# A change to a kernel

A Trainium2 kernel in Tile. Each change is traced through the code before it is run; then its result is given, and at the end why.

## The inputs

From the reference program:

~~~python
D_MODEL = 1024
BATCH = 1
SEQ = 256
DEPTH = 1
ATTN_HEADS = 8
ATTN_KV_HEADS = 2
ATTN_HEAD_DIM = 128
IDX_HEADS = 4
IDX_HEAD_DIM = 64
TOPK_MAX = 256
Q_BLOCK = 128
ROPE_THETA = 500000.0
ROPE_FRACTION = 4
SSD_EXPAND = 2
SSD_D_INNER = SSD_EXPAND * D_MODEL
SSD_HEAD_DIM = 64
SSD_HEADS = SSD_D_INNER // SSD_HEAD_DIM
SSD_GROUPS = 4
SSD_STATE = 128
SSD_CONV = 4
SSD_CHUNK = 128
SSD_CONV_CH = SSD_D_INNER + 2 * SSD_GROUPS * SSD_STATE
MEM_LEN = 256
MEM_HEADS = 4
MEM_HEAD_DIM = D_MODEL // MEM_HEADS
PEER_HEADS = 8
PEER_N_KEYS = 128
PEER_N_EXPERTS = PEER_N_KEYS * PEER_N_KEYS
PEER_KEY_DIM = 128
PEER_TOPK = 16
PEER_TOKEN_BLOCK = 128
N_BRANCHES = 2
EPS = 1e-6
IN_SPLIT_SIZES = (
    ATTN_HEADS * ATTN_HEAD_DIM,
    ATTN_KV_HEADS * ATTN_HEAD_DIM,
    ATTN_KV_HEADS * ATTN_HEAD_DIM,
    IDX_HEADS * IDX_HEAD_DIM,
    IDX_HEAD_DIM,
    IDX_HEADS,
    SSD_D_INNER,
    SSD_CONV_CH,
    SSD_HEADS,
    N_BRANCHES * D_MODEL,
)
GRID_W = 64
CTX_LEN = 256
def setup_inputs(seed=0):
    out = dict(first_inputs(seed))
    for name, value in second_inputs(seed + 1).items():
        if name != "x":
            out[name + "_2"] = value
    return out
def setup_inputs(seed=0):
    import zlib
    import numpy as np
    out = dict(_drawn_inputs(seed))
    spreads = {}
    factors = {'d_skip': 4.212,
     'ssd_norm_g': 3.249,
     'norm_cross_g': 7.531,
     'norm_mem_g': 6.914,
     'norm_ffn_g': 21.568,
     'norm_final_g': 7.733,
     'ctx_2': 47.303,
     'c_ctx_2': 30.348,
     'hg_norm_2': 11.442,
     'sgu_norm_g_2': 9.429,
     'sgu_norm_b_2': 50.197,
     'b_spatial_2': 10.561,
     'conv_b_2': 35.52,
     'norm_ffn_2': 5.251}
    for name, (base, spread) in spreads.items():
        noise = np.random.default_rng([zlib.crc32(name.encode()), seed]).standard_normal(out[name].shape)
        drawn = base * np.exp(spread * noise) if base else spread * noise
        out[name] = __import__('jax').numpy.asarray(drawn.astype(out[name].dtype))
    for name, factor in factors.items():
        out[name] = (out[name] * factor).astype(out[name].dtype)
    return out
~~~

## The kernel

This version passes the check below. Parts that the changes do not touch are left out, as marked.

~~~python
from contextlib import ExitStack
import concourse.bass as bass
import concourse.tile as tile
from concourse import mybir
from concourse._compat import with_exitstack
F32 = mybir.dt.float32
F32R = mybir.dt.float32r
BF = mybir.dt.bfloat16
I32 = mybir.dt.int32
U32 = mybir.dt.uint32
AF = mybir.ActivationFunctionType
ALU = mybir.AluOpType
AX = mybir.AxisListType
PSUM = bass.MemoryType.PSUM
EPS = 1e-6
# ... lines 16 to 18 left out
VEC = {}
_o = 0
for _n, _w in (
    ("norm_mix_g", 8), ("conv_w", 96), ("conv_b", 24), ("ssd_norm_g", 16), ("norm_cross_g", 8),
    ("norm_mem_g", 8), ("norm_ffn_g", 8), ("c_2", 8), ("c_ctx_2", 8), ("b_ada_2", 48),
    ("norm_mix_2", 8), ("norm_ffn_2", 8), ("hg_norm_2", 4), ("conv_w_2", 198), ("conv_b_2", 22),
    ("b_spatial_2", 4),
):
    VEC[_n] = (_o, _w)
    _o += _w
NVEC = _o
VEC_A = (0, VEC["norm_ffn_2"][0])
VEC_C = (VEC["norm_mix_2"][0], NVEC)
ROW = {}
_o = 0
for _n, _w in (
    ("dt_bias", 32), ("a_log", 32), ("d_skip", 32), ("inv", 24), ("norm_final_g", 1024),
    ("norm_final_2", 1024), ("sgu_norm_g_2", 512), ("sgu_norm_b_2", 512),
):
    ROW[_n] = (_o, _w)
    _o += _w
# ... lines 40 to 46 stand in the diff
    V, S, G, PE = nc.vector, nc.scalar, nc.gpsimd, nc.tensor
    KC = 8
    def dump(name, ap):
        if dbg is not None and name in dbg:
            if ap.dtype != dbg[name].dtype:
                ap = ap.bitcast(dbg[name].dtype)
            nc.sync.dma_start(dbg[name], ap)
    const = ctx.enter_context(tc.tile_pool(name="const", bufs=1))
# ... lines 55 to 67 stand in the diff
        return tmp[0].tile(list(shape), dt, name=name, tag=name, bufs=bufs)
    def PM(name="pm"):
        return mm.tile([128, 512], F32, name=name, tag="mm")
    def PT(name="pt"):
        return tp.tile([128, 512], F32, name=name, tag="tp")
    ident = const.tile([128, 128], F32, name="ident")
    nc.sync.dma_start(ident, I["ident"])
    nhalf = const.tile([128, 8], F32, name="nhalf")
    V.memset(nhalf, -0.5)
    env = {}
    def cs(o):
        return env["cst"][:, o:o + 128]
    def vc(n):
        o, w = VEC[n]
        return env["vec"][:, o - env["v0"]:o - env["v0"] + w]
    def load_consts(pool, rng):
        env["cst"] = pool.tile([128, NCST], F32, name="cst", tag="cst", bufs=1)
        env["vec"] = pool.tile([128, rng[1] - rng[0]], F32, name="vec", tag="vec", bufs=1)
        env["v0"] = rng[0]
        nc.sync.dma_start(env["vec"], I["vec"][:, rng[0]:rng[1]])
        nc.sync.dma_start(env["cst"], I["cst"])
    def row(n):
        o, w = ROW[n]
        return I["rows"][0:1, o:o + w].to_broadcast([128, w])
# ... lines 92 to 104 left out
    def raw_load(src, shape):
        r = stream.tile(list(shape), F32, name="raw", tag="raw", bufs=3)
        nc.sync.dma_start(r, src)
        return r
# ... lines 109 to 111 left out
        for kq in range(KQ):
# ... lines 113 to 116 left out
    def proj_t(wd, x, evac):
        n = wd.shape[3]
        pb = [PM(), PM()]
        for k, wh, wl, nk in wchunks(wd):
            hi, lo = x(k)
            for t in range(2):
                o = pb[t][:, 0:n]
                ts = slice(t * 128, t * 128 + 128)
                PE.matmul(o, hi[:, ts], wh, start=k == 0, stop=False)
                PE.matmul(o, hi[:, ts], wl, start=False, stop=False)
                PE.matmul(o, lo[:, ts], wh, start=False, stop=k == nk - 1)
        for t in range(2):
            evac(t, pb[t][:, 0:n])
    def mm_f(wd, x, pool):
        pb = [pool(), pool()]
        for k, wh, wl, nk in wchunks(wd):
            hi, lo = x(k)
            for b in range(4):
                o = pb[b // 2][:, (b % 2) * 256:(b % 2) * 256 + 256]
                ns = slice(b * 128, b * 128 + 128)
                PE.matmul(o, wh[:, ns], hi, start=k == 0 and b % 2 == 0, stop=False)
                PE.matmul(o, wh[:, ns], lo, start=False, stop=False)
                PE.matmul(o, wl[:, ns], hi, start=False, stop=k == nk - 1 and b % 2 == 1)
        return [q.rearrange("p (b t) -> p b t", b=2) for q in pb]
    def proj_f(wd, x, evac):
        for i, q in enumerate(mm_f(wd, x, PM)):
            evac(i, q)
# ... lines 144 to 150 stand in the diff
        for i, ps in enumerate(parts):
            for j, p in enumerate(ps):
# ... lines 153 to 164 stand in the diff
            t = PT()
            tv = t.rearrange("p (b t) -> p b t", b=2)
            for j in range(2):
                for tt in range(2):
                    PE.transpose(tv[:, j, tt * 128:tt * 128 + 128], src(tt, 2 * kp + j), ident)
            for j in range(2):
                k = 2 * kp + j
                g = gain(k) if gain is not None else None
                if g is None:
                    S.copy(hi(k), tv[:, j])
                    V.tensor_sub(lo(k), tv[:, j], hi(k))
                elif bias is None:
                    S.activation(hi(k), tv[:, j], AF.Identity, scale=g)
                    V.scalar_tensor_tensor(lo(k), tv[:, j], g, hi(k).bitcast(F32),
                                           op0=ALU.mult, op1=ALU.subtract)
                else:
                    y = T1()
                    V.tensor_scalar(y, tv[:, j], g, bias(k), op0=ALU.mult, op1=ALU.add)
                    S.copy(hi(k), y)
                    V.tensor_sub(lo(k), y, hi(k))
    def norm_fm(src, pool, tags, gain, bias=None, name=""):
        rs = rstd([[src[:, t]] for t in range(2)], 1024, name)
        xn = []
        for t in range(2):
            x = T4("xn")
            V.tensor_scalar(x, src[:, t], rs[:, t:t + 1], None, op0=ALU.mult)
            xn.append(x)
        hi = pool.tile([128, 8, 256], F32R, name=tags[0], tag=tags[0])
        lo = pool.tile([128, 8, 256], F32R, name=tags[1], tag=tags[1])
        to_fm(lambda tt, k: xn[tt][:, k * 128:k * 128 + 128], lambda k: hi[:, k], lambda k: lo[:, k],
              8, gain, bias)
        return hi, lo
    def softmax(lg, n, w, nm="sx"):
        mx = SM([128, n], nm + "m", bufs=3)
        sm = SM([128, n], nm + "s", bufs=3)
        V.tensor_reduce(mx, lg, axis=AX.X, op=ALU.max, negate=True)
        for i in range(n):
            S.activation(lg[:, i], lg[:, i], AF.Exp, bias=mx[:, i:i + 1], accum_out=sm[:, i:i + 1])
# ... lines 203 to 214 stand in the diff
        tmp[0] = pa.enter_context(tc.tile_pool(name="tA", bufs=2))
        A = pa.enter_context(tc.tile_pool(name="A", bufs=1))
        def B8(name, shape=(128, 8, 256), dt=F32):
            return A.tile(list(shape), dt, name=name, tag="b8", bufs=11)
        h = A.tile([128, 2, 1024], F32, name="h")
        xr = I["x"].rearrange("o (t p) d -> p (o t) d", p=128)
        for t in range(2):
            nc.sync.dma_start(h[:, t], xr[:, t])
        load_consts(A, VEC_A)
        rowA = A.tile([128, 120], F32, name="rowA")
        nc.sync.dma_start(rowA, I["rows"][0:1, 0:120].to_broadcast([128, 120]))
        posi = A.tile([128, 2], I32, name="posi")
        nc.sync.dma_start(posi, I["positions"].rearrange("o (t p) -> p (o t)", p=128),
                          allow_slow_non_contiguous=True)
        cmask = A.tile([128, 2, 256], F32, name="cmask")
        nc.sync.dma_start(cmask, I["cmask"])
        dtb, alog, dsk, inv = rowA[:, 0:32], rowA[:, 32:64], rowA[:, 64:96], rowA[:, 96:120]
        xt = norm_fm(h, xf, ("xhi", "xlo"), lambda k: vc("norm_mix_g")[:, k:k + 1])
        xa = pair(xt)
        dump("xhi", xt[0])
        posf = A.tile([128, 2], F32, name="posf")
        V.tensor_copy(posf, posi)
        ang = A.tile([128, 2, 24], F32, name="ang")
# ... lines 238 to 243 left out
        V.tensor_scalar(kk_, ang, 0.15915494309189535, magic, op0=ALU.mult, op1=ALU.add)
# ... lines 245 to 282 left out
        iw = A.tile([128, 2, 4], F32, name="iw")
# ... lines 284 to 319 left out
        for hp in range(4):
            kv = hp // 2
            pts = []
            for t in range(2):
# ... lines 324 to 331 left out
                V.scalar_tensor_tensor(lv, pv[:, :, 0:sw], 128.0 ** -0.5,
                                       msk[:, t, None, 0:sw].to_broadcast([128, 2, sw]),
                                       op0=ALU.mult, op1=ALU.add)
                softmax(lv, 2, sw)
                pt = PT()
                for j in range(2):
                    for s in range(t + 1):
                        c = (j * (t + 1) + s) * 128
                        PE.transpose(pt[:, c:c + 128], lv[:, j, s * 128:s * 128 + 128], ident)
                st = T2("pT")
                S.copy(st[:, 0:2 * sw], pt[:, 0:2 * sw])
                pts.append(st)
# ... lines 344 to 350 left out
                    PE.matmul(o[:, 128:256], vv(s), pts[1][:, c:c + 128], start=s == 0, stop=s == 1)
            ov = po.rearrange("p (b t) -> p b t", b=2)
            S.copy(ah[:, 2 * hp:2 * hp + 2], ov)
            V.tensor_sub(al[:, 2 * hp:2 * hp + 2], ov, ah[:, 2 * hp:2 * hp + 2])
        dump("ah", ah)
        if stop == "attn":
# ... lines 357 to 385 stand in the diff
        def conv_evac(g):
            dst = T4("cv").rearrange("p (b t) -> p b t", b=4) if g < 4 else bc[:, (g - 4) * 4:(g - 4) * 4 + 4]
            def f(i, p):
                for j in range(2):
                    b = g * 4 + i * 2 + j
                    o = dst[:, i * 2 + j]
                    S.activation(o, p[:, j], AF.Identity, scale=cw[:, b, 3:4], bias=cb[:, b:b + 1])
                    for w in range(3):
                        sh = 3 - w
                        V.scalar_tensor_tensor(o[:, sh:], p[:, j, 0:256 - sh], cw[:, b, w:w + 1], o[:, sh:],
# ... lines 396 to 402 stand in the diff
                        for j in range(4):
                            PE.transpose(q[:, j * 128:j * 128 + 128], dst[:, j, t * 128:t * 128 + 128], ident)
                        V.tensor_copy(xs[t][:, g * 512:g * 512 + 512], q)
                elif g == 4:
                    q = PT()
                    for j in range(4):
                        PE.transpose(q[:, j * 128:j * 128 + 128], dst[:, j, 0:128], ident)
                    V.tensor_copy(bmt, q)
            return f
        for g in (4, 5, 0, 1, 2, 3):
            proj_f(I["w_in"][3 + g], xa, conv_evac(g))
            ada()
        dump("xs0", xs[0])
        dump("bc", bc)
        dt = A.tile([128, 2, 32], F32, name="dt")
        adt = A.tile([128, 2, 32], F32, name="adt")
        eg = A.tile([128, 2, 32], F32, name="eg")
        ax = A.tile([128, 2, 32], F32, name="ax")
        za = A.tile([128, 2, 32], F32, name="za")
        zb = A.tile([128, 2, 32], F32, name="zb")
        def b2(a):
            return a[:, None, :].to_broadcast([128, 2, 32])
        V.tensor_tensor(dt, small[:, :, 324:356], b2(dtb), op=ALU.add)
        V.scalar_tensor_tensor(ax, dt, -1.0, dt, op0=ALU.mult, op1=ALU.max)
        S.activation(ax, ax, AF.Exp, scale=-1.0)
        V.tensor_scalar(za, ax, 2.0, None, op0=ALU.add)
        V.reciprocal(za, za)
        V.tensor_tensor(za, ax, za, op=ALU.mult)
        V.tensor_tensor(zb, za, za, op=ALU.mult)
# ... lines 432 to 435 left out
        V.tensor_tensor(ax, ax, za, op=ALU.mult)
        V.tensor_scalar(dt, dt, 0.0, None, op0=ALU.max)
        V.scalar_tensor_tensor(dt, ax, 2.0, dt, op0=ALU.mult, op1=ALU.add)
# ... lines 439 to 453 left out
        for c in range(2):
# ... lines 455 to 472 left out
            for g in range(4):
                u = T4("u").rearrange("p (h l) -> p h l", h=8)
                V.tensor_tensor(u, cs(C_LE)[:, None, :].to_broadcast([128, 8, 128]),
                                adt[:, c, g * 8:g * 8 + 8, None].to_broadcast([128, 8, 128]), op=ALU.mult)
                for hf in range(2):
                    q = PT()
                    uh = u[:, hf * 4:hf * 4 + 4]
                    PE.matmul(q, cs(C_GT), uh, start=True, stop=True)
                    S.activation(uh, q.rearrange("p (h l) -> p h l", h=4), AF.Exp)
                V.tensor_tensor(u, u, cbm[:, None, g * 128:g * 128 + 128].to_broadcast([128, 8, 128]), op=ALU.mult)
                y = PT()
                for j in range(8):
                    hh = g * 8 + j
                    PE.matmul(y[:, j * 64:j * 64 + 64], u[:, j], xd[:, hh * 64:hh * 64 + 64],
                              start=True, stop=True)
                xg = xs[c][:, g * 512:g * 512 + 512]
                V.tensor_tensor(xg, xg, y, op=ALU.add)
                if c == 1:
                    q = PT()
                    PE.matmul(q, bc[:, 4 + g, 128:256], st[:, g * 512:g * 512 + 512], start=True, stop=True)
                    yo = T2("yo")
                    V.tensor_tensor(xv(yo), xv(q), eg[:, 1, g * 8:g * 8 + 8, None].to_broadcast([128, 8, 64]),
                                    op=ALU.mult)
                    V.tensor_tensor(xg, xg, yo, op=ALU.add)
        dump("y1", xs[1])
        z = [B8(f"z{t}", (128, 2048)) for t in range(2)]
# ... lines 499 to 505 stand in the diff
            ada()
        mk = B8("mk")
        mv = B8("mv", (128, 2, 1024))
        with ExitStack() as pmem:
            mt = B8("mt", (128, 2, 1024))
            mr = I["mem"].rearrange("o (t p) d -> p (o t) d", p=128)
            nc.sync.dma_start(mt, mr)
            rs = rstd([[mt[:, t]] for t in range(2)], 1024, "mem")
            for t in range(2):
                V.tensor_scalar(mt[:, t], mt[:, t], rs[:, t:t + 1], None, op0=ALU.mult)
            mh, ml = B8("mh", dt=F32R), B8("ml", dt=F32R)
            to_fm(lambda tt, k: mt[:, tt, k * 128:k * 128 + 128], lambda k: mh[:, k], lambda k: ml[:, k], 8,
                  lambda k: vc("norm_mem_g")[:, k:k + 1])
            xm = pair((mh, ml))
            for g in range(2):
                proj_f(I["w_cross_kv"][g], xm,
                       lambda i, p, g=g: S.copy(mk[:, g * 4 + i * 2:g * 4 + i * 2 + 2], p))
            for g in range(2):
                proj_t(I["w_cross_kv"][2 + g], xm,
                       lambda t, p, g=g: S.copy(mv[:, t, g * 512:g * 512 + 512], p))
                ada()
        gc = A.tile([128, 8], F32, name="gc")
        V.scalar_tensor_tensor(gc, adaf[:, 8:16, 1], 1.0, vc("norm_mix_2"), op0=ALU.add, op1=ALU.mult)
        ct = B8("ct", (128, 2, 1024))
        nc.sync.dma_start(ct, I["ctx"].rearrange("o (t p) d -> p (o t) d", p=128))
        rs = rstd([[ct[:, t]] for t in range(2)], 1024, "ctx")
        for t in range(2):
            V.tensor_scalar(ct[:, t], ct[:, t], rs[:, t:t + 1], None, op0=ALU.mult)
# ... lines 534 to 565 stand in the diff
        yl = [B8(f"yl{i}", dt=F32R) for i in range(2)]
        to_fm(lambda tt, k: xs[tt][:, k * 128:k * 128 + 128], lambda k: yh[k // 8][:, k % 8],
              lambda k: yl[k // 8][:, k % 8], 16, lambda k: vc("ssd_norm_g")[:, k:k + 1])
        dump("yh0", yh[0])
# ... lines 570 to 586 stand in the diff
            g1 = T4("g1").rearrange("p (b t) -> p b t", b=4)
            proj_f(I["w_in"][15 + g], xa, lambda i, p: gate(i, p, g1))
            proj_f(I["w_ssd_branch"][g], lambda k: (yh[k // 8][:, k % 8], yl[k // 8][:, k % 8]),
                   lambda i, p: br1(i, p, g1))
        def add_h(g):
            def f(t, p):
                hs = h[:, t, g * 512:g * 512 + 512]
                V.tensor_tensor(hs, hs, p, op=ALU.add)
            return f
        for g in range(2):
            proj_t(I["w_out"][g], pair((gh, gl)), add_h(g))
        dump("h1", h)
        xt = norm_fm(h, xf, ("xhi", "xlo"), lambda k: vc("norm_cross_g")[:, k:k + 1])
        qx = B8("qx")
        for g in range(2):
            proj_f(I["w_cross_q"][g], pair(xt),
                   lambda i, p, g=g: S.copy(qx[:, g * 4 + i * 2:g * 4 + i * 2 + 2], p))
        oh, ol = B8("oh", dt=F32R), B8("ol", dt=F32R)
        for hh in range(4):
            pT = T4("pT").rearrange("p (m t) -> p m t", m=2)[:, :, 0:256]
            p = PT()
            pv = p.rearrange("p (t m) -> p t m", t=2)
            for t in range(2):
                for j in range(2):
                    PE.matmul(pv[:, t], qx[:, 2 * hh + j, t * 128:t * 128 + 128], mk[:, 2 * hh + j],
# ... lines 612 to 639 left out
    with ExitStack() as pp:
# ... lines 641 to 721 left out
                    cf_ = R.tile([128, 8, 16], BF, name="cf", bufs=1)
# ... lines 723 to 788 left out
        for n, bp in enumerate(order):
# ... lines 790 to 793 left out
            for i in range(2):
# ... lines 795 to 802 left out
                S.copy(ah_, w)
                V.tensor_sub(al_, w, ah_)
                st_, sp_ = n == 0 and i == 0, n == 63 and i == 1
                for hf in range(2):
                    vh, vl = split(r[:, i, hf * 512:hf * 512 + 512], [128, 512])
                    for t in range(2):
                        ts = slice(t * 128, t * 128 + 128)
                        o = yb[t * 2 + hf]
# ... lines 811 to 816 left out
    tmp[0] = ctx.enter_context(tc.tile_pool(name="tC", bufs=2))
    C = ctx.enter_context(tc.tile_pool(name="C", bufs=1))
    def K1(shape, name, bufs=1, dt=F32):
        return C.tile(list(shape), dt, name=name, tag=name, bufs=bufs)
    h0 = K1([128, 2, 512], "h0")
    nc.sync.dma_start(h0, h0d)
    dump("h0", h0)
    load_consts(C, VEC_C)
    x2 = K1([128, 2, 1024], "x2")
# ... lines 826 to 833 stand in the diff
        for hf in range(2):
            xs_ = x2[:, t, hf * 512:hf * 512 + 512]
            V.tensor_tensor(xs_, xs_, yb[t * 2 + hf], op=ALU.add)
    rs = rstd([[x2[:, t]] for t in range(2)], 1024, "fin")
    for t in range(2):
        V.scalar_tensor_tensor(x2[:, t], x2[:, t], rs[:, t:t + 1], nfg, op0=ALU.mult, op1=ALU.mult)
    dump("x2", x2)
    if stop == "B":
        return
    gm1 = K1([128, 8], "gm1")
# ... lines 844 to 976 stand in the diff
        def b4(a):
            return a[:, :, None].to_broadcast([128, 4, 128])
        mu = SM([128, 4], "mu")
        V.tensor_reduce(mu, wv, axis=AX.X, op=ALU.add)
        V.tensor_scalar(mu, mu, 1.0 / 128, None, op0=ALU.mult)
        V.tensor_tensor(wv, wv, b4(mu), op=ALU.subtract)
        q2 = T2("q2")
        V.tensor_tensor(q2, w, w, op=ALU.mult)
        r4 = SM([128, 4], "r4")
        V.tensor_reduce(r4, heads(q2), axis=AX.X, op=ALU.add)
        V.tensor_scalar(r4, r4, 1.0 / 128, EPS, op0=ALU.mult, op1=ALU.add)
        G.tensor_tensor(r4, r4, nhalf[:, 0:4], op=ALU.pow)
        V.tensor_tensor(wv, wv, b4(r4), op=ALU.mult)
        V.tensor_tensor(w, w, sgr[:, 0:512], op=ALU.mult)
        V.tensor_tensor(w, w, sgr[:, 512:1024], op=ALU.add)
        p = PT()
        for hh in range(4):
            hs = slice(hh * 128, hh * 128 + 128)
            PE.matmul(p[:, hs], ws[:, hh], vg[:, t, hs], start=True, stop=True)
        for hh in range(4):
# ... lines 997 to 1002 stand in the diff
    to_fm(lambda tt, k: mix[:, tt, k * 128:k * 128 + 128], lambda k: mh[:, k], lambda k: ml[:, k], 8,
          lambda k: vc("hg_norm_2")[:, k:k + 1] if k < 4 else None)
    def add_x2(t, g, p, gate):
        s_ = T2("gx")
        fs = slice(g * 512, g * 512 + 512)
        V.tensor_tensor(s_, p, gate[:, fs], op=ALU.mult)
        V.tensor_tensor(x2[:, t, fs], x2[:, t, fs], s_, op=ALU.add)
    for g in range(2):
        proj_t(I["w_out_2"][g], pair((mh, ml)), lambda t, p, g=g: add_x2(t, g, p, gb[0]))
# ... lines 1012 to 1014 left out
    xt = norm_fm(x2, xf, ("xhi", "xlo"), lambda k: gm2[:, k:k + 1], lambda k: adaf[:, 24 + k, 0:1])
    cw2, cb2 = vc("conv_w_2").rearrange("p (b w) -> p b w", w=9), vc("conv_b_2")
# ... lines 1017 to 1019 left out
    def up(g):
        wd = raw_load(I["w_down"][g], [128, 2, 1024])
        def f(i, p):
            b = 2 * g + i
            gs_ = K1([128, 256], "gs_", bufs=3)
            ac = K1([128, 256], "ac", bufs=3)
            S.copy(gs_, p[:, 1])
# ... lines 1027 to 1063 left out
        for hf in range(2):
            add_x2(t, hf, dn[t * 2 + hf], gb[1])
    rs = rstd([[x2[:, t]] for t in range(2)], 1024, "out")
# ... lines 1067 to 1073 left out
def layout(inputs):
# ... lines 1075 to 1084 left out
    for k in ("w_attn_branch", "w_ssd_branch", "w_out", "w_cross_q", "w_cross_kv", "w_cross_out", "w_peer_q",
              "w_ada_2", "w_in_2", "w_out_2"):
        r[k] = _blk(a[k][0])
    r["sub_keys"] = np.ascontiguousarray(a["peer_sub_keys"][0].transpose(3, 0, 1, 2).reshape(128, 2048))
    r["peer_u"] = np.ascontiguousarray(a["peer_u"][0].reshape(128, 64, 2, 8, 128).transpose(1, 4, 2, 3, 0))
    r["peer_v"] = np.ascontiguousarray(a["peer_v"][0].reshape(128, 64, 2, 1024).transpose(1, 0, 2, 3))
    wu = a["w_up_2"][0].reshape(1024, 2, 22, 128).transpose(0, 2, 1, 3).reshape(1024, 5632)
    r["w_up"] = _blk(wu)
    r["w_down"] = np.ascontiguousarray(a["w_down_2"][0].reshape(11, 2, 128, 1024).transpose(0, 2, 1, 3))
    r["w_spatial"] = np.ascontiguousarray(a["w_spatial_2"][0].transpose(2, 0, 1))
    r["ctx"] = np.ascontiguousarray(a["ctx_2"])
    def fm(v):
        return v.reshape(-1, 128).T
    parts = {k: fm(a[k].reshape(-1)) for k in VEC if k not in ("conv_w", "conv_w_2", "b_spatial_2")}
    parts["conv_w"] = a["conv_w"][0, :, 0].reshape(4, 24, 128).transpose(2, 1, 0).reshape(128, 96)
    parts["conv_w_2"] = a["conv_w_2"][0].reshape(9, 22, 128).transpose(2, 1, 0).reshape(128, 198)
    parts["b_spatial_2"] = a["b_spatial_2"][0].T
    r["vec"] = np.ascontiguousarray(np.concatenate([parts[k] for k in VEC], axis=1))
    inv = np.concatenate([np.float32(500000.0) ** (np.float32(-2.0) * np.arange(n, dtype=np.float32) / np.float32(2 * n))
                          for n in (16, 8)]).astype(np.float32)
    rows = {k: a[k].reshape(-1) for k in ROW if k != "inv"}
    rows["inv"] = inv
    r["rows"] = np.ascontiguousarray(np.concatenate([rows[k] for k in ROW])[None])
    i = np.arange(128)
    one = [i[:, None] > i, i[:, None] <= i, i[:, None] >= i, i[:, None] < i, np.ones((128, 128))]
# ... lines 1110 to 1125 stand in the diff
    return r
def kernel(**inputs):
    import numpy as _np
    import concourse.bacc as _bacc
    from concourse.bass_utils import run_bass_kernel_spmd as _run
    nc = _bacc.Bacc("TRN2", target_bir_lowering=False, num_devices=1)
    arrays = layout(inputs)
    aps = {n: nc.dram_tensor(n, a.shape, mybir.dt.from_np(a.dtype), kind="ExternalInput").ap()
# ... lines 1134 to 1139 left out
~~~

## The check

Each version is built for the chip and then run in the instruction-level simulator with its race detector on. The run must end, and the outputs must be finite and agree with the reference within bounds. A version can fail by a data race, a semaphore race, a deadlock, NaN or inf, wrong values, a read of memory that it has not written, or a refusal by the build. The simulator fills memory that was never written with NaN and refuses most reads of bytes that still belong to an earlier tile. Tile gives a tile its slot at its first write; tiles of one tag take their slots in the order in which the code first writes them, while other ready work may be reordered; a deadlock over slots is found when the kernel is built.

## Change 1, to the kernel above

~~~diff
--- before.py
+++ after.py
@@ -40,7 +40,7 @@
 NROW = _o
 C_GT, C_LE, C_GE, C_LT, C_ONE = (i * 128 for i in range(5))
 NCST = 5 * 128
-LEVELS = (64, 32, 16, 8, 4, 2, 1)
+LEVELS = (1, 2, 4, 8, 16, 32, 64)
 @with_exitstack
 def block_kernel(ctx, tc, I, out, dbg=None, stop=None):
     nc = tc.nc
@@ -55,13 +55,15 @@
     stream = ctx.enter_context(tc.tile_pool(name="stream", bufs=2))
     xf = ctx.enter_context(tc.tile_pool(name="xf", bufs=1))
     tmp = [None]
+    t2b = [5]
+    t4b = [3]
     mm = ctx.enter_context(tc.tile_pool(name="mm", bufs=4, space=PSUM))
     tp = ctx.enter_context(tc.tile_pool(name="tp", bufs=4, space=PSUM))
     dram = ctx.enter_context(tc.tile_pool(name="dram", bufs=1, space=bass.MemoryType.DRAM))
-    def T4(name="t4", dt=F32):
-        return tmp[0].tile([128, 1024], dt, name=name, tag="t4", bufs=2)
+    def T4(name="t4", dt=F32, shape=(128, 1024)):
+        return tmp[0].tile(list(shape), dt, name=name, tag="t4", bufs=t4b[0])
     def T2(name="t2", dt=F32, shape=(128, 512)):
-        return tmp[0].tile(list(shape), dt, name=name, tag="t2", bufs=3)
+        return tmp[0].tile(list(shape), dt, name=name, tag="t2", bufs=t2b[0])
     def T1(name="t1", dt=F32, shape=(128, 256)):
         return tmp[0].tile(list(shape), dt, name=name, tag="t1", bufs=3)
     def SM(shape, name, dt=F32, bufs=2):
@@ -144,7 +146,7 @@
     def pair(t):
         hi, lo = t
         return lambda k: (hi[:, k], lo[:, k])
-    def rstd(parts, width, name):
+    def rstd(parts, width, name, half=False):
         n = len(parts)
         m = len(parts[0])
         ss = SM([128, n, m], "ss" + name)
@@ -153,12 +155,15 @@
                 w = p.shape[1]
                 S.activation(T4("sq")[:, 0:w], p, AF.Square, accum_out=ss[:, i, j:j + 1])
         rs = SM([128, n], "rs" + name)
+        iw = (0.25 if half else 1.0) / width
         if m == 1:
-            V.tensor_scalar(rs, ss[:, :, 0], 1.0 / width, EPS, op0=ALU.mult, op1=ALU.add)
+            V.tensor_scalar(rs, ss[:, :, 0], iw, EPS, op0=ALU.mult, op1=ALU.add)
         else:
             V.tensor_add(rs, ss[:, :, 0], ss[:, :, 1])
-            V.tensor_scalar(rs, rs, 1.0 / width, EPS, op0=ALU.mult, op1=ALU.add)
+            V.tensor_scalar(rs, rs, iw, EPS, op0=ALU.mult, op1=ALU.add)
         G.tensor_tensor(rs, rs, nhalf[:, 0:n], op=ALU.pow)
+        if half:
+            V.tensor_scalar(rs, rs, 0.5, None, op0=ALU.mult)
         return rs
     def to_fm(src, hi, lo, nblk, gain=None, bias=None):
         for kp in range(nblk // 2):
@@ -203,12 +208,9 @@
         V.reciprocal(sm, sm)
         V.tensor_tensor(lg, lg, sm[:, :, None].to_broadcast([128, n, w]), op=ALU.mult)
     h0d = dram.tile([128, 2, 512], F32, name="h0d")
-    def log_sig(o, f):
-        u = T2("ls")
-        S.activation(u, f, AF.Abs)
-        S.activation(u, u, AF.Exp, scale=-1.0)
-        S.activation(u, u, AF.Ln, bias=1.0)
-        V.scalar_tensor_tensor(o, f, 0.0, u, op0=ALU.min, op1=ALU.subtract)
+    def silu2(o, x, th, xs=None):
+        S.activation(th, x, AF.Tanh, scale=0.5)
+        V.scalar_tensor_tensor(o, th, 1.0, x if xs is None else xs, op0=ALU.add, op1=ALU.mult)
     adaf = const.tile([128, 48, 2], F32, name="adaf")
     hd = dram.tile([128, 2, 1024], F32, name="hd")
     with ExitStack() as pa:
@@ -357,29 +359,35 @@
             return
         cs2 = A.tile([128, 8, 32], F32, name="cs2")
         V.memset(cs2, 0.0)
-        S.activation(cs2[:, :, 0], vc("c_2"), AF.Silu)
-        S.activation(cs2[:, :, 1], vc("c_ctx_2"), AF.Silu)
-        ada_g = [0]
+        ct2 = A.tile([128, 16], F32, name="ct2")
+        cc = env["vec"][:, VEC["c_2"][0]:VEC["c_2"][0] + 16]
+        silu2(ct2, cc, ct2)
+        V.tensor_scalar(cs2[:, :, 0:2], ct2.rearrange("p (c k) -> p k c", c=2), 0.5, None, op0=ALU.mult)
+        ada_st = [0, None]
         def ada():
-            g = ada_g[0]
-            if g == 12:
-                return
-            ada_g[0] += 1
-            p = PT()
-            for kq in range(2):
-                r = raw_load(I["w_ada_2"][g, kq], [128, 4, 512])
-                for j in range(4):
-                    PE.matmul(p[32 * j:32 * j + 32, :], cs2[:, kq * 4 + j], r[:, j], start=kq == 0, stop=kq == 1,
-                              tile_position=(0, 32 * j))
-            ar = T2("ar")
-            S.copy(ar, p)
-            q = PT()
-            for b in range(4):
-                PE.transpose(q[:, b * 128:b * 128 + 128], ar[:, b * 128:b * 128 + 128], ident)
-            ab = adaf[:, g * 4:g * 4 + 4]
-            V.tensor_reduce(ab, q.rearrange("p (b j c) -> p b c j", b=4, c=32)[:, :, 0:2], axis=AX.X, op=ALU.add)
-            V.tensor_tensor(ab, ab, vc("b_ada_2")[:, g * 4:g * 4 + 4, None].to_broadcast([128, 4, 2]), op=ALU.add)
+            g, prev = ada_st
+            if g < 12:
+                p = PT()
+                for kq in range(2):
+                    r = raw_load(I["w_ada_2"][g, kq], [128, 4, 512])
+                    for j in range(4):
+                        PE.matmul(p[32 * j:32 * j + 32, :], cs2[:, kq * 4 + j], r[:, j], start=kq == 0, stop=kq == 1,
+                                  tile_position=(0, 32 * j))
+                ar = T2("ar")
+                S.copy(ar, p)
+                ada_st[0], ada_st[1] = g + 1, ar
+            else:
+                ada_st[1] = None
+            if prev is not None:
+                q = PT()
+                for b in range(4):
+                    PE.transpose(q[:, b * 128:b * 128 + 128], prev[:, b * 128:b * 128 + 128], ident)
+                ab = adaf[:, g * 4 - 4:g * 4]
+                V.tensor_reduce(ab, q.rearrange("p (b j c) -> p b c j", b=4, c=32)[:, :, 0:2], axis=AX.X, op=ALU.add)
+                V.tensor_tensor(ab, ab, vc("b_ada_2")[:, g * 4 - 4:g * 4, None].to_broadcast([128, 4, 2]), op=ALU.add)
         cw, cb = vc("conv_w").rearrange("p (b w) -> p b w", w=4), vc("conv_b")
+        cwb = env["vec"][:, VEC["conv_w"][0]:VEC["conv_w"][0] + 120]
+        V.tensor_scalar(cwb, cwb, 0.5, None, op0=ALU.mult)
         bc = B8("bc")
         xs = [B8(f"xs{t}", (128, 2048)) for t in range(2)]
         bmt = A.tile([128, 512], F32, name="bmt")
@@ -396,7 +404,9 @@
                                                op0=ALU.mult, op1=ALU.add)
                 if i == 0:
                     return
-                S.activation(dst, dst, AF.Silu)
+                th = T4("th").rearrange("p (b t) -> p b t", b=4)
+                S.activation(th, dst, AF.Tanh)
+                V.scalar_tensor_tensor(dst, th, 1.0, dst, op0=ALU.add, op1=ALU.mult)
                 if g < 4:
                     for t in range(2):
                         q = PT()
@@ -499,7 +509,7 @@
         for g in range(4):
             def zf(t, p, g=g):
                 zs = z[t][:, g * 512:g * 512 + 512]
-                S.activation(zs, p, AF.Silu)
+                silu2(zs, p, zs)
                 xg = xs[t][:, g * 512:g * 512 + 512]
                 V.tensor_tensor(xg, xg, zs, op=ALU.mult)
             proj_t(I["w_in"][9 + g], xa, zf)
@@ -534,32 +544,43 @@
         ch, cl = B8("ch", dt=F32R), B8("cl", dt=F32R)
         to_fm(lambda tt, k: ct[:, tt, k * 128:k * 128 + 128], lambda k: ch[:, k], lambda k: cl[:, k], 8,
               lambda k: gc[:, k:k + 1], lambda k: adaf[:, k, 1:2])
-        cg, ck, cv = B8("cg", (128, 4, 512)), B8("ck", (128, 4, 512)), B8("cv8", (128, 2, 512))
+        cv = B8("cv8", (128, 2, 512))
+        zer = A.tile([128, 256], BF, name="zer")
+        V.memset(zer, 0.0)
+        ckt = B8("ckt", (128, 4, 512))
         for d in range(2):
-            def cf(t, p, d=d):
-                log_sig(cg[:, d * 2 + t], p)
-                S.activation(ck[:, d * 2 + t], p, AF.Sigmoid, scale=-1.0)
-            proj_t(I["w_in_2"][d], pair((ch, cl)), cf)
+            ck = T4("ck", shape=(128, 4, 256))
+            cd = T4("cd", shape=(128, 4, 256))
+            V.memset(cd[:, :, 0:1] if d else cd[:, :, 255:256], 1.0)
+            def cf(i, p, d=d, ck=ck, cd=cd):
+                th = T2("cth", shape=(128, 2, 256))
+                S.activation(th, p, AF.Tanh, scale=0.5)
+                hs = slice(i * 2, i * 2 + 2)
+                V.tensor_scalar(ck[:, hs], th, -0.5, 0.5, op0=ALU.mult, op1=ALU.add)
+                dst, src = (cd[:, hs, 1:256], th[:, :, 0:255]) if d else (cd[:, hs, 0:255], th[:, :, 1:256])
+                V.tensor_scalar(dst, src, 0.5, 0.5, op0=ALU.mult, op1=ALU.add)
+            proj_f(I["w_in_2"][d], pair((ch, cl)), cf)
+            for hh in range(4):
+                ch_ = cd[:, hh] if d else cd[:, hh, ::-1]
+                V.tensor_tensor_scan(ch_, ch_, zer, 1.0, ALU.mult, ALU.add)
+            V.tensor_tensor(ck, ck, cd, op=ALU.mult)
+            for t in range(2):
+                q = PT()
+                for hh in range(4):
+                    PE.transpose(q[:, hh * 128:hh * 128 + 128], ck[:, hh, t * 128:t * 128 + 128], ident)
+                S.copy(ckt[:, d * 2 + t], q)
         proj_t(I["w_in_2"][2], pair((ch, cl)), lambda t, p: S.copy(cv[:, t], p))
         for d in range(2):
-            for t in range(2):
-                p = PT()
-                PE.matmul(p, cs(C_LT if d else C_GT), cg[:, d * 2 + t], start=True, stop=t != d)
-                if t == d:
-                    PE.matmul(p, cs(C_ONE), cg[:, d * 2 + 1 - t], start=False, stop=True)
-                e = T2("ce")
-                S.activation(e, p, AF.Exp)
-                V.tensor_tensor(ck[:, d * 2 + t], ck[:, d * 2 + t], e, op=ALU.mult)
             p = PT()
             for hh in range(4):
                 hs = slice(hh * 128, hh * 128 + 128)
                 for t in range(2):
-                    PE.matmul(p[:, hs], ck[:, d * 2 + t, hs], cv[:, t, hs], start=t == 0, stop=t == 1)
+                    PE.matmul(p[:, hs], ckt[:, d * 2 + t, hs], cv[:, t, hs], start=t == 0, stop=t == 1)
             hc = T2("hc")
             S.copy(hc, p)
             nc.sync.dma_start(h0d[:, d], hc)
         dump("adaf", adaf)
-        rs = rstd([[xs[t][:, 0:1024], xs[t][:, 1024:2048]] for t in range(2)], 2048, "ssd")
+        rs = rstd([[xs[t][:, 0:1024], xs[t][:, 1024:2048]] for t in range(2)], 2048, "ssd", half=True)
         for t in range(2):
             V.tensor_scalar(xs[t], xs[t], rs[:, t:t + 1], None, op0=ALU.mult)
         yh = [B8(f"yh{i}", dt=F32R) for i in range(2)]
@@ -570,17 +591,17 @@
         gm, gh, gl = B8("gm"), B8("gh", dt=F32R), B8("gl", dt=F32R)
         for g in range(2):
             def gate(i, p, dst):
-                S.activation(dst[:, i * 2:i * 2 + 2], p, AF.Sigmoid)
+                S.activation(dst[:, i * 2:i * 2 + 2], p, AF.Tanh, scale=0.5)
             def br0(i, p, gt):
                 o = gm[:, g * 4 + i * 2:g * 4 + i * 2 + 2]
-                V.tensor_tensor(o, p, gt[:, i * 2:i * 2 + 2], op=ALU.mult)
+                V.scalar_tensor_tensor(o, gt[:, i * 2:i * 2 + 2], 1.0, p, op0=ALU.add, op1=ALU.mult)
             def br1(i, p, gt):
                 sl = slice(g * 4 + i * 2, g * 4 + i * 2 + 2)
                 t = gt[:, i * 2:i * 2 + 2]
-                V.tensor_tensor(t, p, t, op=ALU.mult)
+                V.scalar_tensor_tensor(t, t, 1.0, p, op0=ALU.add, op1=ALU.mult)
                 V.tensor_tensor(gm[:, sl], gm[:, sl], t, op=ALU.add)
-                S.copy(gh[:, sl], gm[:, sl])
-                V.tensor_sub(gl[:, sl], gm[:, sl], gh[:, sl])
+                S.mul(gh[:, sl], gm[:, sl], 0.5)
+                V.scalar_tensor_tensor(gl[:, sl], gm[:, sl], 0.5, gh[:, sl].bitcast(F32), op0=ALU.mult, op1=ALU.subtract)
             g0 = T4("g0").rearrange("p (b t) -> p b t", b=4)
             proj_f(I["w_in"][13 + g], xa, lambda i, p: gate(i, p, g0))
             proj_f(I["w_attn_branch"][g], pair((ah, al)), lambda i, p: br0(i, p, g0))
@@ -826,8 +847,6 @@
     nc.sync.dma_start(x2, hd)
     nfg = K1([128, 1024], "nfg")
     nc.sync.dma_start(nfg, row("norm_final_g"))
-    gla = K1([128, 7, 2, 128], "gla")
-    nc.sync.dma_start(gla, I["gla"])
     lmask = K1([128, 7, 128], "lmask", dt=I32)
     nc.sync.dma_start(lmask, I["lmask"])
     for t in range(2):
@@ -844,133 +863,82 @@
     gm2 = K1([128, 8], "gm2")
     V.scalar_tensor_tensor(gm1, adaf[:, 8:16, 0], 1.0, vc("norm_mix_2"), op0=ALU.add, op1=ALU.mult)
     V.scalar_tensor_tensor(gm2, adaf[:, 32:40, 0], 1.0, vc("norm_ffn_2"), op0=ALU.add, op1=ALU.mult)
-    gb = [K1([128, 1024], "g1b"), K1([128, 1024], "g2b")]
-    for w in range(2):
-        for hf in range(2):
-            p = PT()
-            for j in range(4):
-                dg = T1("dg")
-                V.tensor_scalar(dg[:, 0:128], ident, adaf[:, 16 + 24 * w + hf * 4 + j, 0:1], None, op0=ALU.mult)
-                PE.matmul(p[:, j * 128:j * 128 + 128], cs(C_ONE), dg[:, 0:128], start=True, stop=True)
-            S.copy(gb[w][:, hf * 512:hf * 512 + 512], p)
     xt = norm_fm(x2, xf, ("xhi", "xlo"), lambda k: gm1[:, k:k + 1], lambda k: adaf[:, k, 0:1])
     xa = pair(xt)
-    gF = [K1([128, 2, 512], f"gF{d}") for d in range(2)]
-    kF = [K1([128, 2, 4, 128], f"kF{d}") for d in range(2)]
-    vt = K1([128, 2, 512], "vt")
-    qF = K1([128, 2, 4, 128], "qF")
-    for d in range(2):
-        def fe(t, p, d=d):
-            f = T2("f")
-            S.copy(f, p)
-            log_sig(gF[d][:, t], f)
-            q = PT()
-            for j in range(4):
-                PE.transpose(q[:, j * 128:j * 128 + 128], f[:, j * 128:j * 128 + 128], ident)
-            S.activation(kF[d][:, t], q.rearrange("p (h t) -> p h t", h=4), AF.Sigmoid, scale=-1.0)
-        proj_t(I["w_in_2"][d], xa, fe)
-    def qe(i, p):
-        for t in range(2):
-            o = qF[:, t, i * 2:i * 2 + 2]
-            S.activation(o, p[:, :, t * 128:t * 128 + 128], AF.Silu)
-            V.tensor_scalar(o, o, 128.0 ** -0.5, None, op0=ALU.mult)
-    proj_f(I["w_in_2"][3], xa, qe)
-    proj_t(I["w_in_2"][2], xa, lambda t, p: S.copy(vt[:, t], p))
-    Ss = K1([128, 2, 4, 128], "Ss")
-    E6 = K1([128, 6, 4, 128], "E6")
-    def heads(a):
-        return a.rearrange("p (h t) -> p h t", h=4)
-    for t in range(2):
-        kd = T2("kd")
-        V.tensor_tensor(heads(kd), kF[0][:, t], kF[1][:, t], op=ALU.add)
-        p = PT()
-        for hh in range(4):
-            hs = slice(hh * 128, hh * 128 + 128)
-            PE.matmul(p[:, hs], kd[:, hs], qF[:, t, hh], start=True, stop=True)
-        S.copy(Ss[:, t], heads(p))
-        for li, L in enumerate(LEVELS):
-            pf, pb = PT(), PT()
-            for d, pq in ((0, pf), (1, pb)):
-                for hh in range(4):
-                    hs = slice(hh * 128, hh * 128 + 128)
-                    PE.matmul(pq[:, hs], gF[d][:, t, hs], gla[:, li, d], start=True, stop=True)
-            def half(a, w):
-                return a.rearrange("p (n w l) -> p n w l", w=2, l=L)[:, :, w]
-            def fl(a):
-                return a.rearrange("p h t -> p (h t)")
-            kl, ql = T2("kl"), T2("ql")
-            S.activation(half(kl, 0), half(pf, 0), AF.Exp)
-            S.activation(half(ql, 1), half(pf, 1), AF.Exp)
-            S.activation(half(kl, 1), half(pb, 1), AF.Exp)
-            S.activation(half(ql, 0), half(pb, 0), AF.Exp)
-            for w in range(2):
-                V.tensor_tensor(half(kl, w), half(kl, w), half(fl(kF[w][:, t]), w), op=ALU.mult)
-            V.tensor_tensor(ql, ql, fl(qF[:, t]), op=ALU.mult)
-            p = PT()
-            for hh in range(4):
-                hs = slice(hh * 128, hh * 128 + 128)
-                PE.matmul(p[:, hs], kl[:, hs], ql[:, hs], start=True, stop=True)
-            V.copy_predicated(Ss[:, t], lmask[:, li, None, :].to_broadcast([128, 4, 128]), heads(p))
-    et = K1([128, 2, 4], "et")
-    hx = K1([128, 2, 4, 128], "hx")
-    plan = ((0, 0, C_LE, qF), (0, 0, C_GT, kF[0]), (1, 0, C_GE, qF), (0, 1, C_LE, qF), (1, 1, C_LT, kF[1]), (1, 1, C_GE, qF))
-    for i, (d, t, m, mul) in enumerate(plan):
-        p = PT()
-        for hh in range(4):
-            hs = slice(hh * 128, hh * 128 + 128)
-            PE.matmul(p[:, hs], gF[d][:, t, hs], cs(m), start=True, stop=True)
-        S.activation(E6[:, i], heads(p), AF.Exp)
-        if i == 0:
-            V.tensor_copy(et[:, 0], E6[:, i, :, 127])
-        if i == 5:
-            V.tensor_copy(et[:, 1], E6[:, i, :, 0])
-        V.tensor_tensor(E6[:, i], E6[:, i], mul[:, t], op=ALU.mult)
-    for d in range(2):
-        V.tensor_tensor(hx[:, d], heads(h0[:, d]), et[:, d, :, None].to_broadcast([128, 4, 128]), op=ALU.mult)
-    sx = []
-    for kq_, qq_ in ((1, 3), (4, 2)):
-        p = PT()
-        for hh in range(4):
-            PE.matmul(p[:, hh * 128:hh * 128 + 128], E6[:, kq_, hh], E6[:, qq_, hh], start=True, stop=True)
-        s_ = K1([128, 4, 128], f"sx{kq_}")
-        S.copy(s_, heads(p))
-        sx.append(s_)
-    h0v = [heads(h0[:, d]) for d in range(2)]
-    mix = K1([128, 2, 1024], "mix")
-    for t in range(2):
-        p = PT()
-        for hh in range(4):
-            hs = slice(hh * 128, hh * 128 + 128)
-            if t == 0:
-                terms = ((Ss[:, 0, hh], vt[:, 0, hs]), (sx[1][:, hh], vt[:, 1, hs]), (E6[:, 0, hh], h0v[0][:, hh]),
-                         (E6[:, 2, hh], hx[:, 1, hh]))
-            else:
-                terms = ((Ss[:, 1, hh], vt[:, 1, hs]), (sx[0][:, hh], vt[:, 0, hs]), (E6[:, 3, hh], hx[:, 0, hh]),
-                         (E6[:, 5, hh], h0v[1][:, hh]))
-            for i, (a, b) in enumerate(terms):
-                PE.matmul(p[:, hs], a, b, start=i == 0, stop=i == 3)
-        o = mix[:, t, 0:512]
-        S.copy(o, p)
-        q2 = T2("q2")
-        V.tensor_tensor(q2, o, o, op=ALU.mult)
-        r4 = SM([128, 4], "r4")
-        V.tensor_reduce(r4, heads(q2), axis=AX.X, op=ALU.add)
-        V.tensor_scalar(r4, r4, 1.0 / 128, EPS, op0=ALU.mult, op1=ALU.add)
-        G.tensor_tensor(r4, r4, nhalf[:, 0:4], op=ALU.pow)
-        V.tensor_tensor(heads(o), heads(o), r4[:, :, None].to_broadcast([128, 4, 128]), op=ALU.mult)
-    def ge(t, p):
-        s_ = T2("sg")
-        S.activation(s_, p, AF.Silu)
-        V.tensor_tensor(mix[:, t, 0:512], mix[:, t, 0:512], s_, op=ALU.mult)
-    proj_t(I["w_in_2"][4], xa, ge)
     ws = K1([128, 4, 128], "ws")
     nc.sync.dma_start(ws, I["w_spatial"])
     sgr = K1([128, 1024], "sgr")
     nc.sync.dma_start(sgr, I["rows"][0:1, ROW["sgu_norm_g_2"][0]:ROW["sgu_norm_g_2"][0] + 1024].to_broadcast([128, 1024]))
     ut = K1([128, 2, 512], "ut")
     vg = K1([128, 2, 512], "vg")
+    kF = [K1([128, 2, 4, 128], f"kF{d}") for d in range(2)]
+    vt = K1([128, 2, 512], "vt")
+    qF = K1([128, 2, 4, 128], "qF")
+    Pf, Sf, Pb, Sb = (K1([128, 2, 4, 128], n_) for n_ in ("Pf", "Sf", "Pb", "Sb"))
+    V.memset(Sf, 1.0)
+    V.memset(Pb, 1.0)
+    def heads(a):
+        return a.rearrange("p (h t) -> p h t", h=4)
+    def flat(a):
+        return a.rearrange("p t h k -> p (t h k)")
+    def hview(a, i):
+        return a.rearrange("p t h k -> p h t k")[:, 2 * i:2 * i + 2]
+    def tview(a):
+        return a.rearrange("p h (t k) -> p h t k", t=2)
+    for d in range(2):
+        def fe(i, p, d=d):
+            th = T2("th", shape=(128, 2, 256))
+            S.activation(th, p, AF.Tanh, scale=0.5)
+            V.tensor_scalar(hview((Pf, Sb)[d], i), tview(th), 0.5, 0.5, op0=ALU.mult, op1=ALU.add)
+            V.tensor_scalar(hview(kF[d], i), tview(th), -0.5, 0.5, op0=ALU.mult, op1=ALU.add)
+        proj_f(I["w_in_2"][d], xa, fe)
+    def qe(i, p):
+        th = T2("th", shape=(128, 2, 256))
+        silu2(th, p, th)
+        V.tensor_scalar(hview(qF, i), tview(th), 0.5 * 128.0 ** -0.5, None, op0=ALU.mult)
+    proj_f(I["w_in_2"][3], xa, qe)
+    Ss = K1([128, 2, 4, 128], "Ss")
+    def scores(kl, ql, t):
+        p = PT()
+        for hh in range(4):
+            PE.matmul(p[:, hh * 128:hh * 128 + 128], kl[:, t, hh], ql[:, t, hh], start=True, stop=True)
+        return heads(p)
+    SH = [128, 2, 4, 128]
+    kd = K1(SH, "kl", bufs=2)
+    V.tensor_tensor(kd, kF[0], kF[1], op=ALU.add)
+    for t in range(2):
+        S.copy(Ss[:, t], scores(kd, qF, t))
+    for li, L in enumerate(LEVELS):
+        def half(a, w, L=L):
+            return flat(a).rearrange("p (n w l) -> p n w l", w=2, l=L)[:, :, w]
+        def tot(a, w, j, L=L):
+            return half(a, w)[:, :, j:j + 1].to_broadcast([128, 512 // L, L])
+        kl, ql = K1(SH, "kl", bufs=2), K1(SH, "ql", bufs=2)
+        for o, w, a, b in ((kl, 0, kF[0], Sf), (kl, 1, kF[1], Pb), (ql, 0, qF, Sb), (ql, 1, qF, Pf)):
+            V.tensor_tensor(half(o, w), half(a, w), half(b, w), op=ALU.mult)
+        for a, w, b, w2, j in ((Sf, 0, Pf, 1, L - 1), (Pf, 1, Pf, 0, L - 1), (Pb, 1, Sb, 0, 0), (Sb, 0, Sb, 1, 0)):
+            V.tensor_tensor(half(a, w), half(a, w), tot(b, w2, j), op=ALU.mult)
+        for t in range(2):
+            V.copy_predicated(Ss[:, t], lmask[:, li, None, :].to_broadcast([128, 4, 128]), scores(kl, ql, t))
+    hx = K1([128, 2, 4, 128], "hx")
+    V.tensor_tensor(hx[:, 0], heads(h0[:, 0]), Pf[:, 0, :, 127:128].to_broadcast([128, 4, 128]), op=ALU.mult)
+    V.tensor_tensor(hx[:, 1], heads(h0[:, 1]), Sb[:, 1, :, 0:1].to_broadcast([128, 4, 128]), op=ALU.mult)
+    V.tensor_tensor(Sf[:, 0], Sf[:, 0], kF[0][:, 0], op=ALU.mult)
+    V.tensor_tensor(Pb[:, 1], Pb[:, 1], kF[1][:, 1], op=ALU.mult)
+    V.tensor_tensor(Pf, Pf, qF, op=ALU.mult)
+    V.tensor_tensor(Sb, Sb, qF, op=ALU.mult)
+    sx = []
+    for ka, kt, qa in ((Sf, 0, Pf), (Pb, 1, Sb)):
+        p = PT()
+        for hh in range(4):
+            PE.matmul(p[:, hh * 128:hh * 128 + 128], ka[:, kt, hh], qa[:, 1 - kt, hh], start=True, stop=True)
+        s_ = K1([128, 4, 128], f"sx{kt}")
+        S.copy(s_, heads(p))
+        sx.append(s_)
+    proj_t(I["w_in_2"][6], xa, lambda t, p: S.activation(vg[:, t], p, AF.Gelu))
+    proj_t(I["w_in_2"][2], xa, lambda t, p: S.copy(vt[:, t], p))
     proj_t(I["w_in_2"][5], xa, lambda t, p: S.activation(ut[:, t], p, AF.Gelu))
-    proj_t(I["w_in_2"][6], xa, lambda t, p: S.activation(vg[:, t], p, AF.Gelu))
+    mix = K1([128, 2, 1024], "mix")
     for t in range(2):
         w = vg[:, t]
         wv = heads(w)
@@ -997,6 +965,43 @@
             hs = slice(hh * 128, hh * 128 + 128)
             V.scalar_tensor_tensor(mix[:, t, 512 + hh * 128:640 + hh * 128], p[:, hs],
                                    vc("b_spatial_2")[:, hh:hh + 1], ut[:, t, hs], op0=ALU.add, op1=ALU.mult)
+    h0v = [heads(h0[:, d]) for d in range(2)]
+    for t in range(2):
+        p = PT()
+        for hh in range(4):
+            hs = slice(hh * 128, hh * 128 + 128)
+            if t == 0:
+                terms = ((Ss[:, 0, hh], vt[:, 0, hs]), (sx[1][:, hh], vt[:, 1, hs]), (Pf[:, 0, hh], h0v[0][:, hh]),
+                         (Sb[:, 0, hh], hx[:, 1, hh]))
+            else:
+                terms = ((Ss[:, 1, hh], vt[:, 1, hs]), (sx[0][:, hh], vt[:, 0, hs]), (Pf[:, 1, hh], hx[:, 0, hh]),
+                         (Sb[:, 1, hh], h0v[1][:, hh]))
+            for i, (a, b) in enumerate(terms):
+                PE.matmul(p[:, hs], a, b, start=i == 0, stop=i == 3)
+        o = mix[:, t, 0:512]
+        S.copy(o, p)
+        q2 = T2("q2")
+        V.tensor_tensor(q2, o, o, op=ALU.mult)
+        r4 = SM([128, 4], "r4")
+        V.tensor_reduce(r4, heads(q2), axis=AX.X, op=ALU.add)
+        V.tensor_scalar(r4, r4, 1.0 / 128, EPS, op0=ALU.mult, op1=ALU.add)
+        G.tensor_tensor(r4, r4, nhalf[:, 0:4], op=ALU.pow)
+        V.tensor_scalar(r4, r4, 0.5, None, op0=ALU.mult)
+        V.tensor_tensor(heads(o), heads(o), r4[:, :, None].to_broadcast([128, 4, 128]), op=ALU.mult)
+    def ge(t, p):
+        s_ = T2("sg")
+        silu2(s_, p, s_)
+        V.tensor_tensor(mix[:, t, 0:512], mix[:, t, 0:512], s_, op=ALU.mult)
+    proj_t(I["w_in_2"][4], xa, ge)
+    gb = [K1([128, 1024], "g1b"), K1([128, 1024], "g2b")]
+    for w in range(2):
+        for hf in range(2):
+            p = PT()
+            for j in range(4):
+                dg = T1("dg")
+                V.tensor_scalar(dg[:, 0:128], ident, adaf[:, 16 + 24 * w + hf * 4 + j, 0:1], None, op0=ALU.mult)
+                PE.matmul(p[:, j * 128:j * 128 + 128], cs(C_ONE), dg[:, 0:128], start=True, stop=True)
+            S.copy(gb[w][:, hf * 512:hf * 512 + 512], p)
     dump("mix", mix)
     mh = xf.tile([128, 8, 256], F32R, name="mixh", tag="xhi")
     ml = xf.tile([128, 8, 256], F32R, name="mixl", tag="xlo")
@@ -1110,16 +1115,10 @@
     r["ident"] = np.eye(128, dtype=np.float32)
     r["iota"] = np.ascontiguousarray(np.broadcast_to(i, (128, 128)).astype(np.float32))
     r["cst"] = np.ascontiguousarray(np.concatenate(one, axis=1).astype(np.float32))
-    gla, lm = [], []
+    lm = []
     for L in LEVELS:
         blk, lft = i // (2 * L), i % (2 * L) < L
-        mid = blk * 2 * L + L
-        tau = i[:, None]
-        lf = lft[None]
-        gla.append([np.where(lf, (tau > i) & (tau < mid), (tau >= mid) & (tau <= i)),
-                    np.where(lf, (tau >= i) & (tau < mid), (tau >= mid) & (tau < i))])
         lm.append((blk[:, None] == blk) & (lft[:, None] != lft))
-    r["gla"] = np.ascontiguousarray(np.array(gla).transpose(2, 0, 1, 3).astype(np.float32))
     r["lmask"] = np.ascontiguousarray(np.array(lm).transpose(1, 0, 2).astype(np.int32))
     t = np.arange(256).reshape(2, 128).T
     r["cmask"] = np.where(np.arange(256)[None, None, :] <= t[:, :, None], 0.0, NEG).astype(np.float32)
~~~

### Trace

1. Hunks in order.
- `LEVELS` reversed to (1,…,64).
- `t2b=[5]`, `t4b=[3]`: tag "t4" bufs 2→3, "t2" 3→5; `T4` takes a shape.
- `rstd(half=)`: scale 0.25/width, result times 0.5.
- `log_sig` replaced by `silu2` (tanh form).
- `ada()` is skewed: matmul group g now, transpose of group g-1's `ar`.
- `cwb` halves conv weights and bias in place; the conv SiLU uses a "t4" tile `th`.
- z gate: `silu2(zs, p, zs)`.
- Context path: `cg`, `ck` leave "b8"; `ckt`, `zer`, T4 `ck`/`cd`, and a scan arrive.
- Gates in tanh form.
- `gla` removed; the C section is rewritten with prefix products; `gb` moves later; layout drops `gla`.

2. Space in section A. "t4" grows by one 4 KiB slot and "t2" by two 2 KiB slots, 8 KiB per partition in pool tA. `zer` adds 512 B and `ct2` 64 B. "b8" stays at 11 slots. The total before cannot be formed, because several allocations are left out. In C: removed `gla` 7168 B, gF 2×4096, E6 12288, et 32; added Pf, Sf, Pb, Sb 16384, "kl" 8192, "ql" 8192. Net is about +5 KiB, plus 8 KiB in tC. No sum is possible from printed lines.

3. `silu2(ct2, cc, ct2)`: th=o=ct2. Tanh(x/2) is written, then (th+1)*x in place, elementwise. `cc` is 16 columns from c_2; c_ctx_2 follows it in VEC, and v0 is 0 for VEC_A. The rearrange "p (c k) -> p k c" gives [128,8,2], matching `cs2[:, :, 0:2]`; times 0.5 gives SiLU. This agrees.

4. `ada()` skew. First call: g=0, prev None; the p matmuls run, `ar` stored, state (1, ar0). Second: g=1, prev=ar0; slice `adaf[:, 0:4]`, right. Twelfth: g=11 writes 40:44. Thirteenth: g=12, prev=ar11 writes `adaf[:, 44:48]`, state None. Fourteenth: prev None, nothing. Are there thirteen calls? Printed: six in the conv loop, four in the z loop if `ada()` sits inside `for g in range(4)`, two in the mem loop: 12. Indentation: after `for g in range(4):` for z comes `proj_t(...)` then `ada()` at the same indent. Other calls would lie in left-out lines (for instance 439-472, whose chunk loop is partly hidden). Without a thirteenth call, `adaf[:, 44:48]` would be unwritten and later read by `gb` as 16+24+4+3=47. Earlier code needed exactly 12, with the guard `if g == 12: return` showing that extra calls were foreseen. The guard supports surplus calls but does not prove them; the deciding lines are left out.

5. Does `ar` survive between calls? Tag "t2" has 5 slots. Between two calls T2 tiles such as `yo` may be taken. Slot reuse waits for the release of `prev`, whose readers come after other T2 first writes in code order. If 4 other T2 tiles hold the other slots and none is released, the next needs ar's slot, whose last reader comes later in program order: a deadlock if that later reader depends on the waiting tile. In the conv loop, `conv_evac` uses T4 only, so none. In the z loop no T2 is printed. Between the last conv call and the first z call stands the whole SSD chunk loop, with c==1 making four `yo`, and left-out lines possibly more. Five slots: ar plus four yo are at most five tiles at once, and yo tiles recycle: is the fifth other T2 placed in ar's slot or in a free one? Slots come from a free pool, so any released slot serves; ar merely occupies one of five, leaving four. That closes the worry by `t2b = [5]` and the free-pool allocation. Mem loop: apart from `ar`, no T2 use is printed. The scheduler allocates by availability, and `ar` leaves four slots to the others, so likely no cycle.

6. Conv halving. `cwb` spans VEC["conv_w"][0] to +120 = 96+24, conv_w and conv_b adjacent. ACT and DVE then yield half of x, `Tanh(dst)` is tanh(x/2), and (th+1)*dst = SiLU(x). `dst` for g<4 is T4 "cv" and `th` is another T4: two live, three slots, with `conv_evac(g+1)`'s cv created at call time and first written only at its evac. `th` is only written at i==1, after i==0 returned. Order of first writes: cv0, th0, cv1, th1; cv0 is freed by transposes. Closed.

7. z gate: zs = tanh(p/2), then (th+1)*p = 2·SiLU. `xs` doubles; `rstd(half=True)` gives mean(x'²)/4 = mean(x²), then +EPS, pow -0.5, ×0.5, restoring. Left-out uses between would only be dumps. `p` is PSUM and `zs` SBUF: one PSUM input, legal.

8. Context scan. `proj_f` hands p as [128,2,256], features on partitions, head index i*2+b. w_in_2[d] is read by `wd.shape[3]` = 512, so four heads. th = tanh(f/2); ck = 0.5-0.5th = 1-sigmoid. d=0: cd[0:255] = sigmoid at t+1, cd[255]=1; the reversed scan gives cd[t] = product over s>t. C_GT as lhsT gave sums over tau>t: match. d=1: cd[t]=f[t-1], cd[0]=1, forward: the exclusive prefix, match with C_LT.

9. Scan operands: `V.tensor_tensor_scan(ch_, ch_, zer, 1.0, ALU.mult, ALU.add)`: state = data0*state + 0. The output equals data0 with the same reversed view, so each element is read before its own write; one element at a time, no 2-port mode for two sources. `zer` is BF16 against F32: converted on read. Negative steps fit an access pattern. Underflow goes to 0, not NaN. Are start quadrants equal? All at partition 0.

10. Slots there: ck, cd take two T4 slots. The `to_fm` with bias uses T1. For d=1 ck needs the third slot, cd the first freed by d=0's `ck*cd`; fine. The memset to cd is its first write and precedes ck's; the tag order in code is cd, ck. `proj_f` inside uses weight chunks from lines not printed. `ckt` blocks transposed: PE.transpose of ck[feature, t-block] gives [t, feature], 4 heads × 128, matching `ckt[:, d*2+t, hs]`. "b8": one tile less than before (cg, ck, cv → cv, ckt), so pressure falls.

11. Branch gates: tanh/2 then (g+1)*p = 2·sig·p; both halves summed in gm, S.mul 0.5 rounds to gh F32R, and gl = 0.5gm - gh. Right.

12. C prefix levels. Pf starts as f (inclusive prefix), Sf as 1 (exclusive suffix), Sb as b (inclusive suffix), Pb as 1. Level L=1, pairs: kl half0 = k0·Sf, ql half1 = q·Pf: product over tau in (s, t]. Right. kl half1 = k1·Pb, ql half0 = q·Sb: product over [t, s). Right. The old gla gave left key tau>i below mid and right query mid..i: same.

13. Updates: Sf left *= Pf right at L-1 (total of the right block) — before Pf right is altered, since that comes second: Pf right *= Pf left at L-1, left unchanged. Pb right *= Sb left at 0 (left total), then Sb left *= Sb right at 0. Correct order. Does a broadcast input overlap the output? Pf left against Pf right: disjoint. At the last level L=64, n = 1024/128 = 8 per row; `flat` has 2*4*128=1024 elements, so `half` has shape [128, 1024/(2L), L] = [128, 512/L, L], equal to `tot`. L=1: [128,512,1]; fine.

14. `lmask[:, li]` is built from the same reversed LEVELS. For each off-diagonal pair exactly one level differs in side within a common block, so the order of the masked copies is immaterial. Ss diagonal is from kd. copy_predicated reads `scores` in PSUM and int32 mask.

15. Cross: after L=64 Pf is the inclusive prefix within 128, Sf exclusive suffix. hx[0] uses Pf[:,0,:,127] before Pf is multiplied by q; DVE order and tracked dependencies hold it. sx[0] = (Sf k, t=0)·(Pf q, t=1), used as `sx[0]` for t=1; sx[1] = Pb k t=1, Sb q t=0, used for t=0. Old E6: index 2 is (1,0,C_GE,q), the inclusive suffix: match. hx[1] uses Sb[:,1,:,0]. qF carries 128^-0.5 with the 0.5. All terms match.

16. ge: 2·SiLU, offset by r4×0.5 after the pow. `ge` then multiplies mix; r4 applies before. `mix` cols 512+ are written in the sgu loop. `q2`, `heads` are defined before use. `gb` is now made before add_x2, reads cst still in C. `heads` definition precedes all uses. hview gives [128,2(h),2(t),128]; tview [128,2,2,128]; match.

17. PSUM groups: `p[:, hs]` with four starts in a bank, each head's group completed before the next start; a later `first_mm` clears bits only, not data.

18. Weighing: the arithmetic holds throughout. What stays open is the thirteenth `ada()` call, among lines not printed, and the space total. The riskiest new access is `adaf[:, 44:48]`; the guard branch `else: ada_st[1] = None` is written for a thirteenth call, and other risk closes through `t2b = [5]`. Forecast: it passes.

Verdict before the run: it passes the check (chance of passing: 70 in 100).

### Result

The version read memory that it had not written, or went out of bounds.

~~~text
RuntimeError: Attempt to read data for sbuf tensor adaf_77 (id: 8) accessed memory that's uninitialized
~~~

## Trying a fix

Step 4 found it: the printed loops make twelve `ada()` calls, while the skew needs a thirteenth. `adaf_77` in the message is `adaf`; its columns 44 to 47 stay unwritten until `gb` reads them. The repair is one draining call after the mem loop.

~~~diff
--- before.py
+++ after.py
@@ -535,4 +535,5 @@
                        lambda t, p, g=g: S.copy(mv[:, t, g * 512:g * 512 + 512], p))
                 ada()
+        ada()
         gc = A.tile([128, 8], F32, name="gc")
         V.scalar_tensor_tensor(gc, adaf[:, 8:16, 1], 1.0, vc("norm_mix_2"), op0=ALU.add, op1=ALU.mult)
~~~

The added call finds g at 12 and `prev` as the last `ar`, so it writes `adaf[:, 44:48]` while `vec` still holds `b_ada_2`, and it issues no new weight load. A surplus call would do nothing. It takes one more PSUM tile, quickly released, and no SBUF. The remaining risk is a later fault or wrong values that the stopped run hid; the traced arithmetic speaks against that. Chance of passing: 88 in 100.

The patched version passed the check.

The run confirms that one draining `ada()` after the second `w_cross_kv` loop suffices, so nothing later was hidden; the patched version was not run on a chip. The patch cures the fault, since group 11 now gets its transpose and bias. It keeps the skew and gives up no part of the change. Another place, not run, would be a later point before section A ends, while `vec` holds `b_ada_2`; until then the last `ar` keeps one of the five "t2" slots.

## Why change 1 failed

The rule is that a helper which finishes the previous group on each call needs one call more than it has groups. It follows from `ab = adaf[:, g * 4 - 4:g * 4]`. Before the change `adaf[:, g * 4:g * 4 + 4]` was written in its own call, so the last call left nothing pending. On a chip (not run) the upper half of the `gb[1]` gate would come from values never computed, and the output would be harmed.

The trace in hindsight. Step 4 counted the calls rightly and named the slice and the read, then set the shortfall aside for calls that might be hidden. The old `if g == 12: return` does not show that surplus calls exist: with exactly the printed calls it need never fire. Step 18 then took `else: ada_st[1] = None` as written for a thirteenth call, but a branch makes no call. The printed deficit should have carried the verdict, because none of the change's printed hunks adds a call to flush the last group.

Step 10 also reversed its slot order for d=1, although it states the order of first writes correctly just after. The memset of `cd` comes before any write of `ck`, so for d=1 `cd` asks for a slot before `ck`; this did not affect the result.

To carry over. When a change delays a helper's result to its next call, count the calls that run, not only the places that make them: N groups need N+1 calls, or N calls and a separate flush, and the last slice needs a writer before its first reader.
